# A change to a kernel

A Trainium2 kernel in raw Bass. Each change is traced through the code before it is run; then its result is given, and at the end why.

## The inputs

From the reference program:

~~~python
D_MODEL = 1024
BATCH = 1
SEQ = 256
DEPTH = 2
GRID_W = 64
CTX_LEN = 256
EPS = 1e-6
ROPE_THETA = 10000.0
F32 = jnp.float32
A_HEADS = 4
A_QK_DIM = 64
A_V_DIM = 2 * A_QK_DIM
A_WIDTH = A_HEADS * A_V_DIM
A_PROJ = 2 * (A_HEADS * 2 * A_QK_DIM) + A_WIDTH
Q_BLOCK = 128
B_HEADS = 8
B_HEAD = 64
B_WIDTH = B_HEADS * B_HEAD
B_DECAY_LORA = 64
B_AAA_LORA = 64
B_GATE_LORA = 128
B_GN_EPS = 64e-5
B_PROJ = 3 * B_WIDTH + B_DECAY_LORA + B_AAA_LORA + B_GATE_LORA
C_HEADS = 8
C_HEAD = 64
C_WIDTH = C_HEADS * C_HEAD
C_GROUPS = 2
C_REP = C_HEADS // C_GROUPS
C_STATE = 128
C_CONV = 5
C_CHUNK = 128
C_CONV_DIM = C_WIDTH + 2 * C_GROUPS * C_STATE
C_PROJ = C_WIDTH + C_CONV_DIM + 2 * C_HEADS
D_HEADS = 4
D_KEY = 64
D_VAL = 128
D_WIDTH = D_HEADS * D_VAL
D_GATE_LORA = 16
D_GATE_TAU = 16.0
D_CHUNK = 64
D_PROJ = 2 * D_HEADS * D_KEY + 2 * D_WIDTH + D_GATE_LORA
MLP_HIDDEN = 4 * D_MODEL
EVEN_IN = A_PROJ + B_PROJ
ODD_IN = C_PROJ + D_PROJ
MIX_WIDTH = A_WIDTH + B_WIDTH
def setup_inputs(seed=0):
    out = dict(first_inputs(seed))
    for name, value in second_inputs(seed + 1).items():
        if name != "x":
            out[name + "_2"] = value
    return out
def setup_inputs(seed=0):
    import zlib
    import numpy as np
    out = dict(_drawn_inputs(seed))
    spreads = {}
    factors = {'l0_norm1': 3.296,
     'l0_lam_q1': 4.634,
     'l0_lam_q2': 64.0,
     'l0_lam_k2': 4.171,
     'l0_subln': 10.654,
     'l0_w2_f': 8.0,
     'l0_w2_b': 8.0,
     'l0_a0': 8.0,
     'l0_k_k': 10.434,
     'l0_k_a': 3.922,
     'l0_lnx_w': 7.284,
     'l0_lnx_b': 43.844,
     'l1_conv_b': 6.772,
     'l1_d_skip': 200.0,
     'l1_ssm_norm': 28.752,
     'l1_gk_b_f': 8.0,
     'l1_gk_b_b': 8.0,
     'l1_gla_norm': 43.996,
     'sink_2': 8.0,
     'l0_norm2': 3.631,
     'l1_norm2': 5.185,
     'l1_dt_bias_f': 26.616,
     'l1_dt_bias_b': 29.624,
     'l1_a_log_b': 26.816,
     'l1_a_log_f': 8.0}
    for name, (base, spread) in spreads.items():
        noise = np.random.default_rng([zlib.crc32(name.encode()), seed]).standard_normal(out[name].shape)
        drawn = base * np.exp(spread * noise) if base else spread * noise
        out[name] = __import__('jax').numpy.asarray(drawn.astype(out[name].dtype))
    for name, factor in factors.items():
        out[name] = (out[name] * factor).astype(out[name].dtype)
    return out
~~~

## The kernel

This version passes the check below. Parts that the changes do not touch are left out, as marked.

~~~python
from contextlib import ExitStack
import numpy as np
import concourse.bass as bass
from concourse import mybir
F32 = mybir.dt.float32
F32R = mybir.dt.float32r
I32 = mybir.dt.int32
ALU = mybir.AluOpType
ACT = mybir.ActivationFunctionType
LOG_EXP = "natural_log_exp_and_others"
AX_X = mybir.AxisListType.X
P = 128
D = 1024
KT = D // P
LAT = 256
TOK = 512
CH = 128
NCH = TOK // CH
HID = 4096
FF = 2816
SLOTS = 4
SW = 256
# ... lines 23 to 62 left out
        low = (j // (2 * b) == i // (2 * b)) & ((j // b) % 2 == 1) & ((i // b) % 2 == 0)
        high = (j // (2 * b) == i // (2 * b)) & ((j // b) % 2 == 0) & ((i // b) % 2 == 1)
# ... lines 65 to 118 left out
ROWS = [
    [("c", 8), ("c_ctx", 8), ("l0_mod_b", 48), ("l0_norm1", 8), ("l0_norm2", 8), ("l0_mu", 14), ("l0_w0_f", 4),
     ("l0_w0_b", 4), ("l0_a0", 4), ("l0_k_k", 4), ("l0_k_a", 4), ("l0_r_k", 4), ("l0_lnx_w", 4), ("l0_lnx_b", 4),
     ("l0_subln", 1)],
    [("l1_mod_b", 48), ("l1_norm1", 8), ("l1_norm2", 8), ("l1_conv_w", 40), ("l1_conv_b", 8), ("l1_ssm_norm", 4),
     ("l1_gk_b_f", 2), ("l1_gk_b_b", 2), ("l1_gla_norm", 1)],
# ... lines 125 to 136 left out
        self.net, self.nc, self.name, self.sems = net, net.nc, name, []
    def sem(self, what):
        s = self.nc.alloc_semaphore(f"{self.name}_{what}")
        self.sems.append(s)
        return s
# ... lines 142 to 155 left out
        self.net.cleared = self.sems
class Chain:
    def __init__(self, engine, sem):
        self.engine, self.sem, self.n = engine, sem, 0
# ... lines 160 to 170 left out
    def __init__(self, loops, tail, slot, kts=(KT,) * SLOTS, depth=1):
        self.loops, self.tail, self.slot, self.kts, self.depth = loops, tail, slot, kts, depth
# ... lines 173 to 180 left out
    n, count = SLOTS * a.loops + a.tail, SLOTS * (a.loops + b.loops) + a.tail + b.tail
# ... lines 182 to 195 left out
        self.nc, self.ins, self.out, self.cleared = nc, ins, out, []
        self.log_exp_loaded = False
        self.places, self.at = {}, -(-nc.sbuf_base // 32) * 32
# ... lines 199 to 203 left out
        self.XT = sb("XT", [P, KT, TOK])
        self.HT = sb("HT", [P, KT, TOK])
# ... lines 206 to 223 left out
        self.SC = sb("SC", [P, 9240])
# ... lines 225 to 229 left out
        self.ps = [ctx.enter_context(nc.psum_tensor(f"bank{b}", [P, 512], F32)) for b in range(8)]
# ... lines 231 to 242 left out
    def low(self, s, kt, m):
        return self.RINGR[:, s, kt * SW + m * P:kt * SW + m * P + P]
    def ring_half(self, ring, s, m, kts):
        return ring[:, s, 0:kts * SW].rearrange("p (t m) -> p t m", m=SW)[:, :, m * P:m * P + P]
    def high(self, s, m):
        at = (2 * (s % 2) + m) * KT * P
        return self.SCR[:, at:at + KT * P].rearrange("p (t m) -> p t m", m=P)
# ... lines 250 to 252 left out
    def fetch(self, sync, w, i, s):
        view = self.RING[:, s, 0:w.kts[s] * SW].rearrange("p (t m) -> p t m", m=SW)
        sync.dma_start(view, w.slot(i, s)).then_inc(self.ring_loaded[s], 16)
# ... lines 256 to 258 left out
def feed(net, sp, w, used, following, straight=False):
# ... lines 260 to 279 left out
    def __init__(self, high, low, whole=None):
        self.high, self.low, self.whole = high, low, whole
# ... lines 282 to 284 left out
    high, low = net.high(s, m)[:, kt, :], net.low(s, kt, m)
# ... lines 286 to 289 left out
class Modulation:
    FIRST, ALL = 8, 48
    def __init__(self, net, ctx):
        self.net, self.nc = net, net.nc
        self.summed, self.copied, self.folded = (ctx.enter_context(net.nc.semaphore(f"mod_{what}"))
# ... lines 295 to 297 left out
        self.rows = net.SC[:, 8700:8956]
        self.sums = net.ps[7][:, 0:SW]
# ... lines 300 to 306 left out
    def fetch(self, sp, n):
        s, half = n % SLOTS, self.ALL // 2
        view = self.net.RING[:, s, :].rearrange("p (t m) -> p t m", m=SW)
        sp.dma_start(view, self.views[n // half][n % half]).then_inc(self.net.ring_loaded[s], 16)
    def add(self, pe, n, first):
        if n > first:
            self.fold(pe, n - 1, first)
        s = n % SLOTS
        pe.wait_ge(self.net.ring_loaded[s], 16 * (n // SLOTS + 1) + self.base[s])
        for i in range(2):
            for j in range(4):
                kt, group = 4 * i + j, slice(32 * j, 32 * j + 32)
                last = self.nc.tensor.matmul(self.sums[group, :], self.c[:, kt, :],
                                             self.net.RING[:, s, SW * kt:SW * kt + SW], start=(i == 0), stop=(i == 1))
        last.then_inc(self.summed, 1)
    def copy(self, act, n):
        act.wait_ge(self.summed, n + 1)
        if n:
            act.wait_ge(self.folded, n)
        act.activation(self.rows, self.sums, ACT.Copy).then_inc(self.copied, 1)
    def fold(self, pe, n, first):
        pe.wait_ge(self.copied, n + 1)
        for m in range(2):
            last = self.nc.tensor.matmul(self.columns[:, 2 * (n - first) + m, :], self.rows[:, P * m:P * m + P],
                                         self.net.const(C_FOLD, 2), start=True, stop=True)
        last.then_inc(self.folded, 1)
# ... lines 333 to 335 left out
        count, layer, of = 2 * (last + 1 - first), 2 * first // 48, 2 * (first - stage_first)
# ... lines 337 to 341 left out
        net, gain, at = self.net, COL[f"l{layer}_norm{half + 1}"], 48 * layer + 24 * half + 8
# ... lines 343 to 346 left out
    def __init__(self, net, st, name, w, x, before=None, parted=False, banks=8):
        self.net, self.w, self.x, self.before, self.parted, self.banks = net, w, x, before, parted, banks
        self.first_bank = (before.first_bank + before.tiles) % banks if before else 0
        self.high_ready, self.split_ready, self.used, self.taken = (
            st.sem(f"{name}_{what}") for what in ("high_ready", "split_ready", "used", "taken"))
# ... lines 352 to 357 left out
    def bank(self, q, m, tokens=None):
# ... lines 359 to 367 left out
    def high(self, act, q, m):
        net, s = self.net, q % SLOTS
        if m == 0:
            act.wait_ge(net.ring_loaded[s], 16 * (q // SLOTS + 1) + self.base[s])
        if q >= SLOTS:
            act.wait_ge(self.used, 2 * (q - SLOTS) + m + 1)
        elif self.before:
            last = self.before.total - 1 - (self.before.total - 1 - q) % SLOTS
            act.wait_ge(self.before.used, 2 * last + m + 1)
        act.activation(net.high4(s, m)[:, 0:self.w.kts[s], :], net.ring_half(net.RING, s, m, self.w.kts[s]),
                       ACT.Copy).then_inc(self.high_ready, 1)
    def low(self, dve, q, m):
        net, s = self.net, q % SLOTS
        whole, low = (net.ring_half(ring, s, m, self.w.kts[s]) for ring in (net.RING, net.RINGR))
        dve.wait_ge(self.high_ready, 2 * q + m + 1)
        net.nc.vector.tensor_tensor(low, whole, net.high4(s, m)[:, 0:self.w.kts[s], :].bitcast(F32),
                                    ALU.subtract).then_inc(self.split_ready, 1)
    def ready(self, pe, q, m):
        tile = self.tile(q, m)
        pe.wait_ge(self.split_ready, 2 * q + m + 1)
        if q % self.w.depth == 0:
            if tile >= self.banks:
                pe.wait_ge(self.taken, self.released(tile - self.banks))
            elif self.before:
                pe.wait_ge(self.before.taken, self.before.released(self.before.tiles - self.before.banks + tile))
    def passes(self, q, m, kt, tokens, start=None, stop=None):
        net, s, depth, bank = self.net, q % SLOTS, self.w.depth, self.bank(q, m, tokens)
        at = sum(self.w.kts[s - s % depth:s]) + kt
        start = at == 0 if start is None else start
        stop = q % depth == depth - 1 and kt == self.w.kts[s] - 1 if stop is None else stop
        high, low = net.high4(s, m)[:, kt, :], net.low(s, kt, m)
        x_high, x_low = self.x.high[:, at, tokens], self.x.low[:, at, tokens]
        net.nc.tensor.matmul(bank[:, tokens], high, x_high, start=start, stop=False)
        net.nc.tensor.matmul(bank[:, tokens], high, x_low, start=False, stop=False)
        return net.nc.tensor.matmul(bank[:, tokens], low, x_high, start=False, stop=stop)
    def half(self, pe, q, m, tokens, wait=None):
        self.ready(pe, q, m)
        for kt in range(self.w.kts[q % SLOTS]):
# ... lines 406 to 412 left out
        self.net, self.layer, self.half = net, layer, half
        name = f"lead{layer}{half}"
        self.lat_done, self.squared, self.summed, self.rstd_ready, self.scaled, self.high_ready, self.split_ready = (
            st.sem(f"{name}_{what}") for what in ("lat_done", "squared", "summed", "rstd_ready", "scaled",
                                                  "high_ready", "split_ready"))
        self.pool_own, self.act_own = st.sem(f"{name}_pool_own"), st.sem(f"{name}_act_own")
        self.sums, self.square = net.LORA[:, 0, :], net.LORA[:, 1, :]
        self.rstd, self.total = net.SC[:, 8192:8704], net.ps[6]
# ... lines 421 to 441 left out
        net, link = self.net, Chain(act, self.act_own)
# ... lines 443 to 452 left out
    def shift(self, t, j):
        return self.net.MOD[:, 48 * self.layer + 24 * self.half + t, j:j + 1]
    def scale(self, dve, t, j):
        net, tokens = self.net, self.TOKENS[j]
# ... lines 457 to 459 left out
    def low(self, dve, t, j):
        net, tokens = self.net, self.TOKENS[j]
        dve.wait_ge(self.high_ready, KT * j + t + 1)
        net.nc.vector.scalar_tensor_tensor(net.HR[:, t, tokens], net.HT[:, t, tokens], self.shift(t, j),
                                           net.OR[:, t, tokens].bitcast(F32), ALU.add,
                                           ALU.subtract).then_inc(self.split_ready, 1)
# ... lines 466 to 474 left out
def first_mlp_stage(net, w_out, w_ups, w_downs, w_in, in_order, in_widths):
    nc = net.nc
    HT, PT, OT = net.HT[:, :, :], net.PT[:, :, :], net.OT[:, :, :]
    HR, PR, OR = net.HR[:, :, :], net.PR[:, :, :], net.OR[:, :, :]
    normed = Operand(OR, HR)
    hidden = Operand(PR[:, 0:16, :], PR[:, 16:32, :], PT[:, 16:32, :])
    everything = slice(0, TOK)
    lats, rest = Lead.TOKENS
    with Stage(net, "first_mlp") as st:
# ... lines 484 to 572 left out
        def _(act):
            def highs(n):
                if n < len(slots):
                    part, q = slots[n]
                    for m in range(2):
                        part.high(act, q, m)
# ... lines 579 to 603 left out
        def _(dve):
            link = Chain(dve, own)
            def lows(n):
                if n < len(slots):
                    part, q = slots[n]
                    for m in range(2):
                        part.low(dve, q, m)
# ... lines 611 to 669 left out
class OddInputs:
    def __init__(self, net, st, odd):
        self.net, self.odd, self.ssd, self.gla = net, odd, SsdMemory(net), GlaMemory(net)
# ... lines 673 to 678 left out
        split = net.PR[:, 28:30, :].rearrange("p t m -> p (t m)")
        self.high, self.low = (split[:, n:n + 384].rearrange("p (t m) -> p t m", m=48) for n in (0, 384))
# ... lines 681 to 688 left out
        self.sums = ([v.rearrange("p (s m) -> p s m", m=LAT) for v in whole] +
                     [net.PT[:, t:t + n, LAT:TOK] for t, n in ((20, 2), (22, 2), (10, 1), (11, 1))])
# ... lines 691 to 693 left out
        net, nc, ssd = self.net, self.net.nc, self.ssd
# ... lines 695 to 734 left out
        net, ssd = self.net, self.ssd
# ... lines 736 to 759 left out
        net, width = self.net, self.ssd.widths[t]
# ... lines 761 to 771 left out
    def lows(self, dve, link, d):
        low = self.gla.low
        for t in range(2):
            dve.wait_ge(self.gate_raw, 2 * d + t + 1)
            dve.wait_ge(self.gate_abs, 2 * d + t + 1)
            dve.tensor_scalar(low[:, t, :], self.gate_bank(t), self.bias(d, t), 0.0, ALU.add,
                              ALU.min).then_inc(self.gate_low, 1)
        dve.wait_ge(self.gate_low, 2 * d + 2)
    def sum_logs(self, dve, link, d):
        low, cum = self.gla.low, self.gla.cum[:, d]
# ... lines 782 to 791 left out
        net, ssd = self.net, self.ssd
# ... lines 793 to 838 left out
class Renewal:
    def __init__(self, net, st, name, y_gains, gains, y=None):
        self.net, self.y, self.y_gains, self.gains = net, y, y_gains, gains
# ... lines 842 to 846 left out
        self.sums, self.sums_2 = net.G2[:, 0:LAT], net.G2[:, LAT:2 * LAT]
# ... lines 848 to 869 left out
        nc.tensor.matmul(total, ones, self.sums, start=True, stop=False)
# ... lines 871 to 889 left out
        def low(t):
            dve.wait_ge(self.high_ready, t + 1)
            vector.scalar_tensor_tensor(self.net.HR[:, t, 0:LAT], x[t], self.gains[t],
                                        self.net.OR[:, t, 0:LAT].bitcast(F32), ALU.mult,
                                        ALU.subtract).then_inc(self.split_ready, 1)
# ... lines 895 to 907 left out
    def highs(self, act, between={}):
        for t in range(KT):
            act.wait_ge(self.renewed, t + 1)
            act.activation(self.net.OR[:, t, 0:LAT], self.x[t], ACT.Copy, scale=self.gains[t]).then_inc(self.high_ready, 1)
            act.activation(self.squares[t], self.x[t], ACT.Square).then_inc(self.x_squared, 1)
            if t in between:
                between[t]()
# ... lines 915 to 927 left out
class Recall:
    def __init__(self, net, st):
        self.net = net
        (self.rows_in, self.turned, self.copied, self.squared, self.summed_up, self.summed, self.root_ready) = (
            st.sem(f"memory_{what}") for what in ("rows_in", "turned", "copied", "squared", "summed_up", "summed",
                                                  "root_ready"))
        self.rows = net.XT[:, :, LAT:TOK]
        self.raw, self.sums = net.HT[:, :, LAT:TOK], net.G2[:, LAT:2 * LAT]
# ... lines 936 to 950 left out
    def copy(self, act, f):
        act.wait_ge(self.turned, f + 1)
        act.activation(self.raw[:, f, :], self.net.ps[6 + f % 2][:, 0:LAT], ACT.Copy).then_inc(self.copied, 1)
# ... lines 954 to 972 left out
        into = SecondMemory(self.net).memory_root
        act.wait_ge(self.summed, 1)
        link(act.activation(into, self.net.ps[7][:, 0:LAT], ACT.Ln, scale=1.0 / D, bias=self.net.eps(EPS)))
        act.activation(into, into, ACT.Exp, scale=-0.5).then_inc(self.root_ready, 1)
class RecallSplit:
    def __init__(self, net, st, layer):
        self.net, self.mem = net, SecondMemory(net)
        self.gains = [net.par("g_mem_2", KT * layer + t) for t in range(KT)]
        self.high_ready, self.split_ready = st.sem(f"memory{layer}_high_ready"), st.sem(f"memory{layer}_split_ready")
    def high(self, act, t):
        act.activation(self.net.XR[:, t, LAT:TOK], self.mem.memory[:, t, :], ACT.Copy,
                       scale=self.gains[t]).then_inc(self.high_ready, 1)
    def low(self, dve, t):
        dve.wait_ge(self.high_ready, t + 1)
        self.net.nc.vector.scalar_tensor_tensor(self.net.OR[:, t, LAT:TOK], self.mem.memory[:, t, :], self.gains[t],
                                                self.net.XR[:, t, LAT:TOK].bitcast(F32), ALU.mult,
                                                ALU.subtract).then_inc(self.split_ready, 1)
class SecondInput(Part):
# ... lines 991 to 995 left out
    def products(self, pe, renewal, recall_split):
# ... lines 997 to 1040 left out
class Runner:
    def __init__(self, run):
        self.slots = [(part, q) for part in run for q in range(part.total)]
    def highs(self, act, n):
        if n < len(self.slots):
            part, q = self.slots[n]
            for m in range(2):
                part.high(act, q, m)
    def lows(self, dve, n):
        if n < len(self.slots):
            part, q = self.slots[n]
            for m in range(2):
                part.low(dve, q, m)
def second_mlp_stage(net, w_out, w_up, w_down, w_in, following):
    nc, mem = net.nc, SecondMemory(net)
    HT, PT, OT = net.HT[:, :, :], net.PT[:, :, :], net.OT[:, :, :]
    HR, PR, OR, XR = net.HR[:, :, :], net.PR[:, :, :], net.OR[:, :, :], net.XR[:, :, :]
    lats, rest = slice(0, LAT), slice(LAT, TOK)
    gains = lambda name, layer: [net.par(name, KT * layer + t) for t in range(KT)]
    with Stage(net, "second_mlp") as st:
        mixed = Part(net, st, "out1", w_out, Operand(HR[:, :, lats], OR[:, :, lats], OT[:, :, lats]), banks=6)
        normed = Operand(OR[:, :, lats], HR[:, :, lats])
# ... lines 1063 to 1226 left out
class LatentLead:
# ... lines 1228 to 1263 left out
    def shift(self, t):
        return self.net.MOD[:, 48 * self.layer + 24 * self.half + t, 0:1]
    def highs(self, act, between={}):
        for t in range(KT):
            act.wait_ge(self.scaled, t + 1)
            act.activation(self.net.OR[:, t, 0:LAT], self.net.HT[:, t, 0:LAT], ACT.Identity,
                           bias=self.shift(t)).then_inc(self.high_ready, 1)
            if t in between:
                between[t]()
# ... lines 1273 to 1286 left out
class SecondMixers:
# ... lines 1288 to 1423 left out
    def on_act(self, act, between={}):
# ... lines 1425 to 1436 left out
        def copy(u):
            act.wait_ge(self.turned, u + 1)
            if u >= 4:
                act.wait_ge(self.out_ready, u // 2 - 1)
            act.activation(mem.prob_t[:, u % 4, :], self.turned_bank(u)[:, :], ACT.Copy).then_inc(self.copied_by_act, 1)
# ... lines 1442 to 1486 left out
    def on_dve(self, dve, link):
# ... lines 1488 to 1525 left out
        def copy(u):
            dve.wait_ge(self.turned, u + 1)
            if u >= 4:
                dve.wait_ge(self.out_ready, u // 2 - 1)
            nc.vector.tensor_copy(mem.prob_t[:, u % 4, :], self.turned_bank(u)[:, :]).then_inc(self.copied_by_dve, 1)
# ... lines 1531 to 1559 left out
def second_layer_stage(net, layer, w_out, w_ffn_in, w_ffn_out, w_in, following):
    nc, mem = net.nc, SecondMemory(net)
    PT, OT = net.PT[:, :, :], net.OT[:, :, :]
    HR, PR, OR, XR = net.HR[:, :, :], net.PR[:, :, :], net.OR[:, :, :], net.XR[:, :, :]
# ... lines 1564 to 1571 left out
    with Stage(net, f"second_layer{layer}") as st:
        out = Part(net, st, "out", w_out, Operand(HR[:, :, lats], OR[:, :, lats], OT[:, :, lats]), banks=6)
        normed = Operand(OR[:, :, lats], HR[:, :, lats])
# ... lines 1575 to 1592 left out
        turned, copied, stored = st.sem("turned"), [st.sem(f"copied{a}") for a in range(2)], st.sem("stored")
# ... lines 1594 to 1615 left out
        def _(pe):
# ... lines 1617 to 1648 left out
            else:
                fed.sum_first(pe)
                for t in range(KT):
# ... lines 1652 to 1654 left out
                    for a in range(2):
                        step = nc.tensor.transpose(net.ps[a + 2 * (t // 4)][:, P * (t % 4):P * (t % 4) + P],
                                                   net.XT[:, t, P * a:P * a + P], net.const(C_IDENT))
                        if t % 4 == 3:
                            step.then_inc(turned, 1)
        @st.scalar
        def _(act):
# ... lines 1662 to 1671 left out
            for n, t in enumerate(order):
                act.wait_ge(group_scaled, n + 1)
                act.activation(out.x.high[:, t], out.x.whole[:, t], ACT.Copy).then_inc(group_high, 1)
            for n, (part, q) in enumerate(runner.slots):
# ... lines 1676 to 1681 left out
                for m in range(2):
                    if part is out:
                        act.wait_ge(out.used, 2 * q + m + 1)
                        if out.tile(q, m) >= KT - 2:
                            mixed.square_last(act, m, out.bank(q, m)[:, lats])
                        act.activation(PT[:, 2 * q + m, lats], out.bank(q, m)[:, lats], ACT.Copy).then_inc(out.taken, 1)
# ... lines 1688 to 1693 left out
                    elif part is down and q % part.w.depth == part.w.depth - 1:
                        act.wait_ge(down.used, 2 * q + m + 1)
# ... lines 1696 to 1698 left out
                        act.activation(OT[:, tile, lats], down.bank(q, m)[:, lats], ACT.Copy).then_inc(down.taken, 1)
# ... lines 1700 to 1715 left out
            if last:
                for n in range(2):
                    act.wait_ge(turned, 2 * n + 2)
                    act.activation(rows[:, 1, 512 * n:512 * n + 512], net.ps[1 + 2 * n][:, :],
                                   ACT.Copy).then_inc(copied[1], 1)
        @st.vector
        def _(dve):
# ... lines 1723 to 1740 left out
            for n, (part, q) in enumerate(runner.slots):
# ... lines 1742 to 1745 left out
                for m in range(2):
                    if part is gates and q % 2 == 0:
                        dve.wait_ge(gates.used, 2 * q + m + 1)
# ... lines 1749 to 1752 left out
                    elif part is gates:
                        low, top, whole = (v[:, q - 1 + m, :] for v in (hidden.low, hidden.high, hidden.whole))
                        dve.wait_ge(gates.used, 2 * q + m + 1)
# ... lines 1756 to 1768 left out
                if n == at_in - 1:
                    fed.renew(dve, link, {} if last else {2: lambda: runner.lows(dve, at_in + 2)})
                    if not last:
                        for m in range(2):
                            inward.take(dve, 0, m, fed)
                        runner.lows(dve, at_in + 3)
            if last:
                for n in range(2):
                    dve.wait_ge(turned, 2 * n + 1)
                    nc.vector.tensor_copy(rows[:, 0, 512 * n:512 * n + 512], net.ps[2 * n][:, :]).then_inc(copied[0], 1)
def first_stage(net, mod, w_in):
    nc, ins, n_first = net.nc, net.ins, mod.FIRST
    rows = net.PT[:, 31, 0:3 * P].rearrange("p (g m) -> p g m", m=P)
# ... lines 1782 to 1801 stand in the diff
        shifted_by_dve, shifted_by_act, high_ready, split_ready = (
            st.sem("shifted_by_dve"), st.sem("shifted_by_act"), st.sem("high_ready"), st.sem("split_ready"))
        lam_exp, lam_sums, own, act_own = st.sem("lam_exp"), st.sem("lam_sums"), st.sem("dve_own"), st.sem("act_own")
# ... lines 1805 to 1810 stand in the diff
            for n, name in enumerate(("x", "ctx")):
                for t in range(2):
                    sp.dma_start(tokens[:, 2 * n + t, :], ins[name][0, P * t:P * t + P, :]).then_inc(x_in[2 * n + t], 16)
            for k, n in enumerate(slots):
# ... lines 1815 to 1824 stand in the diff
                sp.dma_start(net.WDG[:, :, at:at + 16],
                             w1[:, col:col + 16].rearrange("(t k) m -> k t m", k=P)).then_inc(late_in, 16)
            part.fetch_all(sp, None)
            sp.wait_ge(late_in, 48)
        @st.gpsimd
        def _(pool):
            pool.memset(mod.c, 0.0).then_inc(zeroed, 1)
            pool.memset(net.WF[:, :, :, :], 0.0).then_inc(zeroed, 1)
            small = [(net.LORA[0:64, 0, :], ins["l0_w2_f"]), (net.LORA[0:64, 1, :], ins["l0_w2_b"]),
                     (net.LORA[64:128, 0, :], ins["l0_a2"]), (net.G2[:, :], ins["l0_g2"]),
                     (net.GUP[:, 0, :], ins["l1_gk_up_f"]), (net.GUP[:, 1, :], ins["l1_gk_up_b"])]
            for n, name in enumerate(("l1_dt_bias_f", "l1_dt_bias_b", "l1_a_log_f", "l1_a_log_b",
                                      "l1_d_skip")):
                small.append((net.HEADROW[:, 8 * n:8 * n + 8], ins[name].partition_broadcast(P)))
            small.append((net.SINKROW[:, :], ins["sink_2"].rearrange("a b -> (a b)").partition_broadcast(P)))
            for n, name in enumerate(("l0_lam_q1", "l0_lam_k1", "l0_lam_q2", "l0_lam_k2")):
                small.append((net.LAMROW[:, n, :], ins[name].partition_broadcast(P)))
            pool.wait_ge(zeroed, 2)
# ... lines 1843 to 1845 left out
            for layer in range(2):
                for g in range(4):
                    o = 64 * (g % 2)
                    pool.dma_start(net.WF[o:o + 64, layer, g // 2, o:o + 64],
                                   ins["w_fourier_2"][layer, g]).then_inc(smalls_in, 16)
            pool.wait_ge(smalls_in, 16 * (len(small) + 8))
        @st.tensor
        def _(pe):
            ident = net.const(C_IDENT)
            def add(k):
                pe.wait_ge(slot_in[k % 3], 16 * (k // 3 + 1))
                if k:
                    pe.wait_ge(mod.copied, k)
                for i in range(2):
                    for j in range(4):
                        kt, group = 4 * i + j, slice(32 * j, 32 * j + 32)
                        last = nc.tensor.matmul(mod.sums[group, :], mod.c[:, kt, :], landing[k % 3][:, SW * kt:SW * kt + SW],
                                                start=(i == 0), stop=(i == 1))
                last.then_inc(mod.summed, 1)
            def fold(k):
                pe.wait_ge(mod.copied, k + 1)
# ... lines 1867 to 1933 stand in the diff
                if q == 8:
                    pe.wait_ge(aff_ready, KT // 2)
                    pe.wait_ge(rows_in[1], 16 * n_late_rows)
                    turn_rows(1, net.ps[6])
                elif q == 9:
                    pe.wait_ge(cols_ready, 2)
                    turn_rows(2, net.ps[6])
        @st.scalar
        def _(act):
            link = Chain(act, act_own)
            def highs(q):
# ... lines 1945 to 1963 stand in the diff
                act.wait_ge(normed, t + 1)
                for j, at in parts:
                    h = HT[:, t, at:at + LAT]
                    act.activation(h, h, ACT.Identity, scale=net.AFF[:, 0, t, j:j + 1],
                                   bias=net.MOD[:, t, j:j + 1]).then_inc(shifted_by_act, 1)
                act.wait_ge(shifted_by_dve, p + 1)
# ... lines 1970 to 1979 stand in the diff
                act.activation(mod.c[:, :, n], net.ps[6][:, 8 * n:8 * n + 8], ACT.Silu).then_inc(c_ready, 1)
            net.log_exp_loaded = False
            load_log_exp(net, act)
            for t in range(NCH):
                act.wait_ge(x_in[t], 16)
# ... lines 1985 to 2009 stand in the diff
                for m in range(2):
                    act.wait_ge(part.used, 2 * q + m + 1)
                    act.activation(net.PT[:, 2 * q + m, :], part.bank(q, m)[:, :], ACT.Copy).then_inc(part.taken, 1)
# ... lines 2013 to 2016 left out
        def _(dve):
            link = Chain(dve, own)
            def lows(q):
                if q < part.total:
                    for m in range(2):
                        part.low(dve, q, m)
            def take_rows(g, bank):
                r = sum(count for _, count in ROWS[g])
                dve.wait_ge(rows_turned, g + 1)
                nc.vector.tensor_copy(net.PAR[:, P * g:P * g + r], bank[:, 0:r]).then_inc(cols_ready, 1)
            def modulate(p):
                dve.wait_ge(mod.folded, 2 * p + 2)
                b, n1 = COL["l0_mod_b"], COL["l0_norm1"] + 2 * p
                wide = lambda at: net.PAR[:, at:at + 2].unsqueeze(2).to_broadcast([P, 2, 2])
                nc.vector.tensor_tensor(net.MOD[:, 2 * p:2 * p + 2, :], sections[:, 4 * p:4 * p + 2, :], wide(b + 2 * p), ALU.add)
                link(nc.vector.tensor_tensor(net.MOD[:, 8 + 2 * p:10 + 2 * p, :], sections[:, 4 * p + 2:4 * p + 4, :],
                                             wide(b + 8 + 2 * p), ALU.add))
# ... lines 2034 to 2040 stand in the diff
                    h = HT[:, 2 * p, at:at + LAT]
# ... lines 2042 to 2067 stand in the diff
            nc.vector.tensor_scalar(net.DER[:, 14:28], mu, -1.0, 1.0, ALU.mult, ALU.add)
            k_a = net.PAR[:, COL["l0_k_a"]:COL["l0_k_a"] + 4]
            nc.vector.tensor_scalar(net.DER[:, 28:32], k_a, -1.0, 1.0, ALU.mult, ALU.add)
            nc.vector.tensor_scalar(net.DER[:, 32:33], net.par("l0_subln"), 1.0 - LAM_INIT, None, ALU.mult)
            for q in range(part.total):
                if q >= 2:
                    lows(q + 2)
# ... lines 2075 to 2088 left out
def diff_prepare_stage(net, mod):
    nc = net.nc
    values = net.SC[:, 0:2048].rearrange("p (t m) -> p t m", m=512)
    part = net.SC[:, 2048:2048 + 2 * LAT].rearrange("p (b m) -> p b m", m=LAT)
    with Stage(net, "diff_prepare") as st:
        rotated, added, turned, own = st.sem("rotated"), st.sem("added"), st.sem("turned"), st.sem("dve_own")
        @st.sync
        def _(sp):
            for n in range(mod.FIRST, mod.FIRST + SLOTS):
                mod.fetch(sp, n)
        @st.tensor
        def _(pe):
# ... lines 2101 to 2105 left out
            for t in range(NCH):
# ... lines 2107 to 2109 left out
                last.then_inc(turned, 1)
        @st.scalar
        def _(act):
            for t in range(NCH):
                act.wait_ge(turned, t + 1)
# ... lines 2115 to 2126 left out
def diff_attention_stage(net, mod, first_slot, last_slot):
# ... lines 2128 to 2137 left out
    with Stage(net, "diff_attention") as st:
        scored, max_ready, exp_ready = st.sem("scored"), st.sem("max_ready"), st.sem("exp_ready")
        mixed_ready, turned, turned_copied = st.sem("mixed_ready"), st.sem("turned"), st.sem("turned_copied")
# ... lines 2141 to 2236 left out
        def _(dve):
# ... lines 2238 to 2245 left out
            def shift(t):
                f = net.PT[:, 12 + t, :]
                dve.wait_ge(damped, t + 1)
                nc.vector.scalar_tensor_tensor(f, near[t], net.DER[:, t:t + 1], f, ALU.mult, ALU.add)
# ... lines 2250 to 2290 left out
def group_norm_stage(net, name, groups, n, eps, adds=(), mod=None, slot=None):
    nc = net.nc
    with Stage(net, name) as st:
        squared, summed, rstd_ready = st.sem("squared"), st.sem("summed"), st.sem("rstd_ready")
# ... lines 2295 to 2399 left out
def rwkv_prepare_stage(net, mod, first_slot, last_slot):
# ... lines 2401 to 2404 left out
    square, norm = net.HT[:, 0:4, :], net.OT[:, 4:8, :]
    a_in, norm_in = ([net.ps[n][:, :] for n in banks] for banks in ((1, 2, 3, 1), (2, 3, 1, 6)))
    decay_in, turned_in = ([net.ps[n][:, :] for n in banks] for banks in ((4, 5, 6, 0), (4, 5, 0, 2)))
    with Stage(net, "rwkv_prepare") as st:
        own, act_own = st.sem("dve_own"), st.sem("act_own")
        tanh_ready, a_summed, a_ready = st.sem("tanh_ready"), st.sem("a_summed"), st.sem("a_ready")
        squared, normed, floor_ready, root_ready = (st.sem("squared"), st.sem("normed"), st.sem("floor_ready"),
# ... lines 2412 to 2414 left out
        turned = st.sem("turned")
# ... lines 2416 to 2586 left out
def rwkv_chunks_stage(net, d):
# ... lines 2588 to 2603 left out
    with Stage(net, f"rwkv_chunks{d}") as st:
# ... lines 2605 to 2614 left out
        def _(pe):
            def products(n, cp):
# ... lines 2617 to 2755 left out
        def _(dve):
# ... lines 2757 to 2778 left out
            for j, c in enumerate(chunks):
# ... lines 2780 to 2784 left out
                if j < 7:
# ... lines 2786 to 2788 left out
                    sums = net.ps[2][:, 0:256].rearrange("p (t m) -> p t m", t=4)
# ... lines 2790 to 2802 left out
def rwkv_finish_stage(net, mod, first_slot, last_slot, following):
# ... lines 2804 to 2808 left out
    rstd = net.PT[:, 8:12, :]
# ... lines 2810 to 2931 left out
def odd_scan_stage(net):
# ... lines 2933 to 2945 left out
    with Stage(net, "odd_scan") as st:
# ... lines 2947 to 2952 left out
        turned, tokens_ready = st.sem("turned"), st.sem("tokens_ready")
        shifted, exped, k_scaled = st.sem("shifted"), st.sem("exped"), st.sem("k_scaled")
        @st.tensor
        def _(pe):
# ... lines 2957 to 3004 left out
            def products(c):
                for g in range(2):
                    last = nc.tensor.matmul(net.ps[2 + c][:, P * g:P * g + P], net.PT[:, 8 + g, CH * c:CH * c + CH],
                                            net.PT[:, 10 + g, CH * c:CH * c + CH], start=True, stop=True)
                last.then_inc(cb_ready, 1)
# ... lines 3010 to 3137 left out
        def _(dve):
# ... lines 3139 to 3177 left out
            def shift_halves(d):
                cum, shift, mids = gla.cum[:, d], gla.shift[:, d], cross[d][1]
# ... lines 3180 to 3188 left out
            def shift_cross(d):
                cum, shift, edge = gla.cum[:, d], gla.shift[:, d], cross[d][2]
# ... lines 3191 to 3198 left out
            def shift_end(d):
                qh, cum, shift, end = cross[d][0][0], gla.cum[:, d], gla.shift[:, d], cross[d][3]
# ... lines 3201 to 3241 left out
def gla_scan_stage(net, following):
# ... lines 3243 to 3251 left out
    with Stage(net, "gla_scan") as st:
        att_raw, att_ready = st.sem("att_raw"), st.sem("att_ready")
        turned, ktok_ready, state_summed, state_ready = (st.sem("turned"), st.sem("ktok_ready"), st.sem("state_summed"),
# ... lines 3255 to 3465 left out
def program(nc, ins, out):
    with ExitStack() as ctx:
# ... lines 3468 to 3480 left out
        HT, HR, OR = net.HT[:, :, :], net.HR[:, :, :], net.OR[:, :, :]
# ... lines 3482 to 3514 left out
~~~

## The check

Each version is built for the chip and then run in the instruction-level simulator with its race detector on. The run must end, and the outputs must be finite and agree with the reference within bounds. A version can fail by a data race, a semaphore race, a deadlock, NaN or inf, wrong values, a read of memory that it has not written, or a refusal by the build. The simulator fills memory that was never written with NaN and refuses most reads of bytes that still belong to an earlier tile.

## Change 1, to the kernel above

~~~diff
--- before.py
+++ after.py
@@ -1782,20 +1782,21 @@
     tokens = net.PT[:, 0:2 * NCH, :].rearrange("p t m -> p (t m)").rearrange("p (t d) -> p t d", d=D)
     square, rstd = net.PT[:, 8:10, :].rearrange("p t m -> p (t m)"), net.PT[:, 30, :]
     sums, roots = net.SC[:, 8960:8964], net.SC[:, 8964:8968]
+    mod_rows = [mod.rows, net.SC[:, 8968:9224]]
     spread, sections = net.ps[6][:, :], net.ps[6][:, 0:4 * n_first].rearrange("p (k n) -> p k n", n=2)
     slots = [n for p in range(n_first // 2) for n in (p, n_first // 2 + p)]
     landing = [net.PT[:, 16 + 4 * n:20 + 4 * n, :].rearrange("p t m -> p (t m)") for n in range(3)]
     HT, HR, OR = net.HT[:, :, :], net.HR[:, :, :], net.OR[:, :, :]
     parts = ((0, 0), (1, LAT))
     everything = slice(0, TOK)
-    by_pairs = 2
-    copy_order = [6, 7, 0, 1, 2, 3, 4, 5]
+    by_pairs = 3
+    turn_order, copies_by_dve, copies_by_act = [7, 6, 0, 3, 1, 4, 2, 5], [7, 6, 0, 1, 2], [3, 4, 5]
     with Stage(net, "first") as st:
         const_in, c_in, late_in = st.sem("const_in"), st.sem("c_in"), st.sem("late_in")
         x_in, slot_in = [st.sem(f"x{t}_in") for t in range(NCH)], [st.sem(f"slot{n}_in") for n in range(3)]
         rows_in = [st.sem(f"rows{g}_in") for g in range(2)]
-        zeroed, c_turned, c_ready, turned, copied = (st.sem("zeroed"), st.sem("c_turned"), st.sem("c_ready"),
-                                                     st.sem("turned"), st.sem("copied"))
+        zeroed, c_turned, c_ready, turned = st.sem("zeroed"), st.sem("c_turned"), st.sem("c_ready"), st.sem("turned")
+        copied, copied_by_act = st.sem("copied"), st.sem("copied_by_act")
         rows_turned, cols_ready = st.sem("rows_turned"), st.sem("cols_ready")
         root_ready, root_spread, rstd_ready, normed, aff_ready = (st.sem("root_ready"), st.sem("root_spread"),
                                                                   st.sem("rstd_ready"), st.sem("normed"), st.sem("aff_ready"))
@@ -1805,6 +1806,17 @@
         smalls_in = net.smalls_in
         n_late_rows = sum(len(t) for t in ROWS[1:])
         part = Part(net, st, "in0", w_in, Operand(OR, HR), banks=6)
+        places = [(g, sum(c for _, c in tile[:n]), name, count)
+                  for g, tile in enumerate(ROWS) for n, (name, count) in enumerate(tile)]
+        n_now = len(ROWS[0])
+        def fetch_rows(queue, some):
+            for g, r, name, count in some:
+                a = ins[name]
+                if len(a.shape) == 2:
+                    a = a.rearrange("a b -> (a b)")
+                into = rows[r:r + count, g, :]
+                queue.dma_start(into, a.rearrange("(t p) -> t p", p=P)).then_inc(
+                    c_in if g == 0 and r < 16 else rows_in[min(g, 1)], 16)
         @st.sync
         def _(sp):
             sp.dma_start(net.CONST[:, 0:C_OVER], ins["const_1"][:, 0:C_OVER]).then_inc(const_in, 16)
@@ -1815,10 +1827,12 @@
                 if k >= 3:
                     sp.wait_ge(mod.summed, k - 2)
                 sp.dma_start(landing[k % 3].rearrange("p (t m) -> p t m", m=SW), mod.views[0][n]).then_inc(slot_in[k % 3], 16)
+                if k == 0:
+                    fetch_rows(sp, places[2:n_now])
                 if k in (1, 5):
                     net.fetch(sp, w_in, 0, k // 4)
-            for s in (2, 3):
-                net.fetch(sp, w_in, 0, s)
+            net.fetch(sp, w_in, 0, 2)
+            net.fetch(sp, w_in, 0, 3)
             sp.dma_start(net.CONST[:, C_OVER:N_CONST], ins["const_1"][:, C_OVER:N_CONST]).then_inc(late_in, 16)
             w1 = ins["l1_w_in"]
             for at, col in ((0, 1536), (16, 3088)):
@@ -1867,67 +1881,81 @@
                 if k % 2 == 0 and k:
                     pe.wait_ge(aff_ready, k // 2)
                 for m in range(2):
-                    last = nc.tensor.matmul(sections[:, 2 * k + m, :], mod.rows[:, P * m:P * m + P],
+                    last = nc.tensor.matmul(sections[:, 2 * k + m, :], mod_rows[k % 2][:, P * m:P * m + P],
                                             net.const(C_FOLD, 2), start=True, stop=True)
                 last.then_inc(mod.folded, 1)
             def turn_rows(g, bank):
                 r = sum(count for _, count in ROWS[g])
                 nc.tensor.transpose(bank[:, 0:r], rows[0:r, g, :], ident[0:r, 0:r]).then_inc(rows_turned, 1)
-            def products(q, kts):
-                for m in range(2):
-                    if kts[0] == 0:
-                        part.ready(pe, q, m)
-                    for kt in kts:
-                        pe.wait_ge(split_ready, kt + 1)
-                        step = part.passes(q, m, kt, everything)
-                    if kts[-1] == KT - 1:
-                        step.then_inc(part.used, 1)
+            def products(q, m, kts):
+                if kts[0] == 0:
+                    part.ready(pe, q, m)
+                for kt in kts:
+                    pe.wait_ge(split_ready, kt + 1)
+                    step = part.passes(q, m, kt, everything)
+                if kts[-1] == KT - 1:
+                    step.then_inc(part.used, 1)
             pe.wait_ge(const_in, 16)
             pe.wait_ge(c_in, 32)
             nc.tensor.transpose(net.ps[6][:, 0:16], rows[0:16, 0, :], ident[0:16, 0:16]).then_inc(c_turned, 1)
             for t in range(NCH):
                 pe.wait_ge(x_in[t], 16)
-                for f in range(KT):
+                for f in turn_order if t == NCH - 1 else range(KT):
                     if t == 0 and f == 6:
                         pe.wait_ge(c_ready, 2)
                     last = nc.tensor.transpose(net.ps[f][:, P * t:P * t + P], tokens[:, t, P * f:P * f + P], ident)
-                last.then_inc(turned, 1)
-            pe.wait_ge(c_ready, 2)
+                    if t == NCH - 1:
+                        last.then_inc(turned, 1)
             pe.wait_ge(copied, 2)
-            add(0)
             pe.wait_ge(root_ready, 1)
             for t in range(NCH):
                 last = nc.tensor.matmul(spread[:, P * t:P * t + P], roots[:, t:t + 1].to_broadcast([P, P]), ident,
                                         start=True, stop=True)
             last.then_inc(root_spread, 1)
+            add(0)
+            pe.wait_ge(rows_in[0], 16 * (len(ROWS[0]) - 2))
+            pe.wait_ge(copied_by_act, len(copies_by_act))
+            turn_rows(0, net.ps[5])
             add(1)
-            pe.wait_ge(rows_in[0], 16 * (len(ROWS[0]) - 2))
-            pe.wait_ge(copied, KT)
-            turn_rows(0, net.ps[5])
             pe.wait_ge(rstd_ready, 1)
             fold(0)
             fold(1)
-            products(0, (0, 1))
+            pe.wait_ge(copied, len(copies_by_dve))
+            products(0, 0, (0, 1))
             add(2)
+            products(0, 1, (0,))
+            add(3)
             fold(2)
-            add(3)
+            products(0, 1, (1,))
             fold(3)
+            products(1, 0, (0, 1))
+            products(1, 1, (0, 1))
+            products(0, 0, (2, 3))
+            products(0, 1, (2, 3))
+            add(4)
+            products(1, 0, (2, 3))
+            add(5)
+            fold(4)
+            products(1, 1, (2,))
+            fold(5)
+            products(1, 1, (3,))
             pe.wait_ge(cols_ready, 1)
-            products(0, (2, 3))
-            add(4)
-            fold(4)
-            add(5)
-            fold(5)
-            products(0, (4, 5))
-            products(1, (0, 1))
+            for kts in ((0, 1), (2, 3)):
+                for m in range(2):
+                    products(2, m, kts)
+            products(0, 0, (4, 5))
             add(6)
-            products(1, (2, 3))
+            products(0, 1, (4,))
+            add(7)
             fold(6)
-            add(7)
-            products(1, (4, 5))
+            products(0, 1, (5,))
             fold(7)
+            for q in (1, 2):
+                for m in range(2):
+                    products(q, m, (4, 5))
             for q in range(by_pairs):
-                products(q, (6, 7))
+                for m in range(2):
+                    products(q, m, (6, 7))
             for q in range(by_pairs, part.total):
                 for m in range(2):
                     part.half(pe, q, m, everything)
@@ -1945,19 +1973,11 @@
                 if q < part.total:
                     for m in range(2):
                         part.high(act, q, m)
-            def fetch_rows(some):
-                for g, r, name, count in some:
-                    a = ins[name]
-                    if len(a.shape) == 2:
-                        a = a.rearrange("a b -> (a b)")
-                    into = rows[r:r + count, g, :]
-                    act.dma_start(into, a.rearrange("(t p) -> t p", p=P)).then_inc(
-                        c_in if g == 0 and r < 16 else rows_in[min(g, 1)], 16)
             def copy(k):
                 act.wait_ge(mod.summed, k + 1)
-                if k:
-                    act.wait_ge(mod.folded, k)
-                act.activation(mod.rows, mod.sums, ACT.Copy).then_inc(mod.copied, 1)
+                if k > 1:
+                    act.wait_ge(mod.folded, k - 1)
+                act.activation(mod_rows[k % 2], mod.sums, ACT.Copy).then_inc(mod.copied, 1)
             def operand(p):
                 act.wait_ge(aff_ready, p + 1)
                 t = 2 * p + 1
@@ -1970,10 +1990,7 @@
                 act.activation(OR[:, t - 1, :], HT[:, t - 1, :], ACT.Copy).then_inc(high_ready, 1)
                 act.wait_ge(shifted_by_act, 2 * p + 2)
                 act.activation(OR[:, t, :], HT[:, t, :], ACT.Copy).then_inc(high_ready, 1)
-            places = [(g, sum(c for _, c in tile[:n]), name, count)
-                      for g, tile in enumerate(ROWS) for n, (name, count) in enumerate(tile)]
-            n_now = len(ROWS[0])
-            fetch_rows(places[:n_now])
+            fetch_rows(act, places[:2])
             act.wait_ge(c_turned, 1)
             act.wait_ge(zeroed, 1)
             for n in range(2):
@@ -1985,25 +2002,31 @@
                 link(act.activation(square, tokens[:, t, :], ACT.Square, accum_out=sums[:, t:t + 1]))
             link(act.activation(roots, sums, ACT.Ln, scale=1.0 / D, bias=net.eps(EPS)))
             act.activation(roots, roots, ACT.Exp, scale=-0.5).then_inc(root_ready, 1)
-            copy(0)
+            for f in copies_by_act:
+                act.wait_ge(turned, turn_order.index(f) + 1)
+                act.activation(net.XT[:, f, :], net.ps[f][:, :], ACT.Copy).then_inc(copied_by_act, 1)
             act.wait_ge(root_spread, 1)
             act.activation(rstd, spread, ACT.Copy).then_inc(rstd_ready, 1)
+            copy(0)
             copy(1)
+            part.high(act, 0, 0)
             operand(0)
-            highs(0)
+            part.high(act, 0, 1)
             copy(2)
+            part.high(act, 1, 0)
             copy(3)
+            part.high(act, 1, 1)
             operand(1)
             copy(4)
+            part.high(act, 2, 0)
             copy(5)
+            part.high(act, 2, 1)
             operand(2)
-            highs(1)
             copy(6)
             copy(7)
             operand(3)
-            highs(2)
             highs(3)
-            fetch_rows(places[n_now:])
+            fetch_rows(act, places[n_now:])
             for q in range(part.total):
                 if q >= 2:
                     highs(q + 2)
@@ -2034,7 +2057,7 @@
                 nc.vector.scalar_tensor_tensor(net.AFF[:, 0, 2 * p:2 * p + 2, :], net.MOD[:, 8 + 2 * p:10 + 2 * p, :], 1.0,
                                                wide(n1), ALU.add, ALU.mult).then_inc(aff_ready, 1)
                 dve.wait_ge(aff_ready, p + 1)
-            def operand(p):
+            def shift(p):
                 modulate(p)
                 dve.wait_ge(normed, 2 * p + 1)
                 for j, at in parts:
@@ -2042,26 +2065,39 @@
                     step = nc.vector.tensor_scalar(h, h, net.AFF[:, 0, 2 * p, j:j + 1], net.MOD[:, 2 * p, j:j + 1],
                                                    ALU.mult, ALU.add)
                 step.then_inc(shifted_by_dve, 1)
+            def split(p):
                 for t in (2 * p, 2 * p + 1):
                     dve.wait_ge(high_ready, t + 1)
                     nc.vector.tensor_tensor(HR[:, t, :], HT[:, t, :], OR[:, t, :].bitcast(F32),
                                             ALU.subtract).then_inc(split_ready, 1)
-            dve.wait_ge(turned, NCH)
-            for f in copy_order:
+            def norm(t):
+                if t in copies_by_act:
+                    dve.wait_ge(copied_by_act, copies_by_act.index(t) + 1)
+                else:
+                    dve.wait_ge(copied, copies_by_dve.index(t) + 1)
+                nc.vector.tensor_tensor(HT[:, t, :], net.XT[:, t, :], rstd, ALU.mult).then_inc(normed, 1)
+            for f in copies_by_dve:
+                dve.wait_ge(turned, turn_order.index(f) + 1)
                 nc.vector.tensor_copy(net.XT[:, f, :], net.ps[f][:, :]).then_inc(copied, 1)
+            dve.wait_ge(rstd_ready, 1)
+            norm(0)
+            norm(1)
             take_rows(0, net.ps[5])
             dve.wait_ge(cols_ready, 1)
-            dve.wait_ge(copied, KT)
-            dve.wait_ge(rstd_ready, 1)
-            for t in range(KT):
-                nc.vector.tensor_tensor(HT[:, t, :], net.XT[:, t, :], rstd, ALU.mult).then_inc(normed, 1)
-            operand(0)
-            lows(0)
-            operand(1)
-            operand(2)
+            shift(0)
+            part.low(dve, 0, 0)
+            split(0)
+            part.low(dve, 0, 1)
+            for t in range(2, KT):
+                norm(t)
             lows(1)
-            operand(3)
+            shift(1)
+            split(1)
             lows(2)
+            shift(2)
+            split(2)
+            shift(3)
+            split(3)
             lows(3)
             mu = net.PAR[:, COL["l0_mu"]:COL["l0_mu"] + 14]
             nc.vector.tensor_scalar(net.DER[:, 0:14], mu, 0.5, None, ALU.mult)
~~~

### Trace

1. Inventory, in diff order.
 - Setup: `mod_rows` adds `SC[:, 8968:9224]`. `by_pairs` becomes 3. The copies of ps[0..7] into XT split into `copies_by_dve` [7,6,0,1,2] and `copies_by_act` [3,4,5], and `copied_by_act` is new.
 - `fetch_rows` moves up and takes a queue. SP loads `places[2:n_now]` after landing slot 0, and ACT keeps `places[:2]` and the late rows.
 - PE: `turned` counts per bank in the last token pass, the root spread precedes `add(0)`, `products` takes one m, and a new interleave follows.
 - ACT: `copy` alternates buffers, copies three banks into XT, and issues highs one by one.
 - DVE: `operand` is split into `shift` and `split`, `norm` waits per tile, and the order is new.

2. Space. `SC` is `[P, 9240]`. `mod.rows` is 8700:8956, `sums` 8960:8964, `roots` 8964:8968, and the new buffer 8968:9224, so it fits and touches none of these. Does it meet `mod.c`? The definition of `mod.c` is left out, so its place cannot be checked. `high4` is also left out. No printed line puts anything else at 8968:9224.

3. Row loads. `ROWS[0]` has 15 entries. ACT sends two (r = 0 and 8) to `c_in`, 32 in all, which matches `c_in, 32`. SP sends 13 with r >= 16 to `rows_in[0]`, 208 in all, which matches `16 * (len(ROWS[0]) - 2)`. Each semaphore is waited at its full sum. The 127 rows transposed into ps[5] include the c rows, covered by the `c_in` wait.

4. Turning. In the last pass the order 7,6,0,3,1,4,2,5 gives `turned` 1 to 8. DVE waits 1,2,3,5,7; ACT waits 4,6,8 for banks 3,4,5. The Trainium skill's TensorE page states that matmuls complete in program order, so each count also covers the earlier token passes into that bank. Could a reader share a bank with the writer? Each bank's last transpose has signalled, and PE has moved to another bank.

5. Reuse of those banks.
 - ps[6] gets the spread after `copied` 2 (banks 7 and 6) and `root_ready`. ps[7] gets `add(0)` after the same wait.
 - ps[5] gets `turn_rows` after `copied_by_act` 3.
 - Products write tiles 0..5 (the body of `bank` is left out; `banks=6` and `first_bank` 0 suggest ps[0..5]). Before them PE has `copied_by_act` 3 and waits `copied` 5, so all of XT is out of those banks.
 - The last pair, q=2, could reach ps[5] while DVE reads the rows; `pe.wait_ge(cols_ready, 1)` stands before it.

6. The removed `c_ready` wait before `add(0)`: the wait at t=0, f=6 remains on the same PE queue, so `mod.c` is ready. The removed `copied, KT` wait on DVE is replaced inside `norm`: t=0,1,2 wait `copied` 3,4,5; t=3,4,5 wait `copied_by_act` 1,2,3; t=6,7 wait `copied` 2,1. All match the list positions. `normed` still rises in t order.

7. Spread. ACT reads ps[6] after `root_spread`. Meanwhile PE uses ps[7] and ps[5]; `fold(0)`, the next writer of ps[6], waits `rstd_ready`. ACT's three XT copies before the spread wait need only `turned`, so there is no circle there.

8. Double buffer. `copy(0)` and `copy(1)` fill separate buffers. `copy(2)` waits `folded` 1, and `copy(7)` waits 6, which covers the `fold(5)` that read buffer 1. `fold(k)` reads `mod_rows[k % 2]` after `copied` k+1. `add(k)` waits `copied` k before overwriting ps[7]. Each reuse is closed.

9. Sections in ps[6]. `modulate(0)` reads after `folded` 2. PE's next write there is `fold(2)`, which waits `aff_ready` 1; `fold(4)` waits 2 and `fold(6)` waits 3. The AFF write increments last, after both section reads on DVE's ordered queue. No bank meeting.

10. Is there a deadlock in the first trip?
 - ACT does spread, `copy(0)`, `copy(1)`, high(0,0), and `operand(0)`, which needs `aff_ready` 1, `normed` 2 and `shifted_by_dve` 1.
 - DVE does norm 0 and 1, rows (PE has turned them before `add(1)`), `shift(0)` on folds 0 and 1, low(0,0) on high(0,0), and `split(0)` on ACT's operand. Low(0,1) then needs high(0,1), which follows the operand.
 - PE passes products(0,0,(0,1)), `add(2)` on `copied` 2, and products(0,1,(0,)) on the second part split. It closes.

11. Middle.
 - ACT `copy(2)` needs `summed` 3 and `folded` 1. High(1,0) needs ring slot 1, fetched by SP at k=5 after `summed` 3, already reached.
 - `copy(3)` needs `summed` 4; PE's `add(3)` waits only `copied` 3. High(1,1) gives DVE `lows(1)`.
 - `shift(1)` needs `folded` 4, and PE reaches `fold(3)` without `lows(1)`. Then products on q=1 take part splits 3 and 4, and products on kt 2,3 take `split(1)`, fed by `operand(1)`.
 - `add(4)` needs `copied` 4. `copy(4)` follows `operand(1)`.
 - High(2,0) needs ring slot 2, issued after SP's k=7 wait, `summed` 5, given by `add(4)`. The landing loads for adds 5, 6 and 7 wait `summed` 3, 4 and 5, all earlier.
 - `fold(5)` waits `copied` 6; `copy(5)` needs `add(5)` and `folded` 4, and PE runs both before `fold(5)`.

12. Last trips. q=2 needs part splits 5 and 6; DVE's `lows(2)` stands before `shift(2)` and waits only ACT highs before `operand(2)`. Products at kt 4,5 use `split(2)`, whose `folded` 6 is reached. `add(6)` and `add(7)` take `copied` 6 and 7, and `copy(6)` and `copy(7)` need `folded` 5 and 6. `fold(6)` precedes products(0,1,(5,)). `shift(3)` needs `folded` 8, before PE's kt 6,7 waits. `highs(3)` and `lows(3)` follow and depend on no later PE work.

13. Coverage of kt. q0m0: 01,23,45,67. q0m1: 0,1,23,4,5,67. q1m0: 01,23,45,67. q1m1: 01,2,3,45,67. q2, both halves: 01,23,45,67. Each kt occurs once in order, so `start` at 0 and `stop` at 7 are right. Six open groups sit in separate banks, so no group's start clears another's bits, the danger the Trainium skill's PSUM page describes. `used` rises in (q, m) order, as its readers expect.

14. Element chain. `shift(p)` waits `normed` 2p+1. ACT writes the odd tile and reads the even tile after `shifted_by_dve` p+1. `split` waits `high_ready` t+1, which follows both writes. Moving part lows between them touches only ring memory and highs. ACT copies PSUM to SBUF at fp32, which is legal.

15. Weighing. Every printed wait count matches its increments, and the three compute queues and SP make progress through the whole interleave. The riskiest access is the second `mod_rows` buffer: its reuse is closed by `act.wait_ge(mod.folded, k - 1)`, while its address rests on `mod.c` lying elsewhere, a line left out. A clash there would give a race or wrong values, but nothing printed supports it. The forecast is a pass.

Verdict before the run: it passes the check (chance of passing: 84 in 100).

### Result

The version passed the check. It also gave the right result on a Trainium2 chip.

## Why change 1 passed

A near version failed with a data race:

~~~text
PsumBankConflict: PSUM bank conflict (core 0): PE WRITE(bank7) and the earlier Activation READ(bank7) both use PSUM bank 7, partitions 0-31, and nothing orders them: the earlier instruction is Activation instruction #15 and engine PE is only synchronized with Activation instructions through #10.
Prior Instruction I-1081 : ACT Activation wait:S[mod_summed]>=1 out=[dt.float32@SC_69_set+8700:[[9240, 128], [1, 256]]] in=[dt.float32@bank7_set:[[512, 128], [1, 256]], 0, 1, 0] func=ActivationFunctionType.Copy  update:S[mod_copied]++1
[cut]
~~~

From that version to this one:

~~~diff
--- before.py
+++ after.py
@@ -1783,5 +1783,4 @@
     square, rstd = net.PT[:, 8:10, :].rearrange("p t m -> p (t m)"), net.PT[:, 30, :]
     sums, roots = net.SC[:, 8960:8964], net.SC[:, 8964:8968]
-    mod_sums = [net.ps[7][:, 0:SW], net.ps[7][:, SW:2 * SW]]
     mod_rows = [mod.rows, net.SC[:, 8968:9224]]
     spread, sections = net.ps[6][:, :], net.ps[6][:, 0:4 * n_first].rearrange("p (k n) -> p k n", n=2)
@@ -1870,10 +1869,10 @@
             def add(k):
                 pe.wait_ge(slot_in[k % 3], 16 * (k // 3 + 1))
-                if k > 1:
-                    pe.wait_ge(mod.copied, k - 1)
+                if k:
+                    pe.wait_ge(mod.copied, k)
                 for i in range(2):
                     for j in range(4):
                         kt, group = 4 * i + j, slice(32 * j, 32 * j + 32)
-                        last = nc.tensor.matmul(mod_sums[k % 2][group, :], mod.c[:, kt, :], landing[k % 3][:, SW * kt:SW * kt + SW],
+                        last = nc.tensor.matmul(mod.sums[group, :], mod.c[:, kt, :], landing[k % 3][:, SW * kt:SW * kt + SW],
                                                 start=(i == 0), stop=(i == 1))
                 last.then_inc(mod.summed, 1)
@@ -1915,8 +1914,8 @@
             last.then_inc(root_spread, 1)
             add(0)
-            add(1)
             pe.wait_ge(rows_in[0], 16 * (len(ROWS[0]) - 2))
             pe.wait_ge(copied_by_act, len(copies_by_act))
             turn_rows(0, net.ps[5])
+            add(1)
             pe.wait_ge(rstd_ready, 1)
             fold(0)
@@ -1979,5 +1978,5 @@
                 if k > 1:
                     act.wait_ge(mod.folded, k - 1)
-                act.activation(mod_rows[k % 2], mod_sums[k % 2], ACT.Copy).then_inc(mod.copied, 1)
+                act.activation(mod_rows[k % 2], mod.sums, ACT.Copy).then_inc(mod.copied, 1)
             def operand(p):
                 act.wait_ge(aff_ready, p + 1)
~~~

The easiest place to break was bank 7. All eight `add(k)` calls write `mod.sums`, which is `net.ps[7][:, 0:SW]`, and ACT's `copy(k)` reads it. Doubling `mod_rows` relaxes only the SBUF side, through `act.wait_ge(mod.folded, k - 1)`. The PSUM side stays single, and `pe.wait_ge(mod.copied, k)` under `if k:` holds each `add(k)` until `copy(k - 1)` has finished reading.

The near version split `mod_sums` into two column halves of the same bank and waited only under `if k > 1`, for `k - 1`. `add(1)` then had no wait on `copy(0)`. The message names the read: I-1081, waiting `S[mod_summed]>=1` and writing `SC` at +8700, which is `copy(0)`. The unnamed PE write is `add(1)`: `add(0)` comes before that read, and `add(2)` onward waits `mod.copied` at 1 or more. `add(1)` stood before the `copied_by_act` wait there, which fits PE being synchronized only through Activation instruction #10 while the read is #15.

The rule comes from the message and the PSUM skill page alike: two engines must not touch one bank in the same 32-partition quadrant unordered, and disjoint columns do not help. The page measures such pairs as a collision on trn2; no chip run of the near version is shown.

The trace in hindsight. The forecast was right. Step 8 decided it: "`add(k)` waits `copied` k before overwriting ps[7]" is the line whose weakening failed in the near version. Step 15 ranked the second `mod_rows` buffer riskier than bank 7.

One step has false words. Step 11: "PE's `add(3)` waits only `copied` 3". It also waits `slot_in[0]` at 32, from `16 * (k // 3 + 1)`; that load waits `summed` 1, so no circle follows.

Steps 2, 5 and 13 rested partly on left-out lines: the places of `mod.c` and `high4`, and the body of `bank`. The pass shows no clash there in the simulator, and the right result on the chip is consistent with it.

To carry over. When a PSUM-to-SBUF handoff is double-buffered, check both sides separately: a second SBUF buffer relaxes only the consumer's wait, and two column halves of one PSUM bank still need the writer to wait for the other engine's read.
